# A change to a kernel

A Trainium2 kernel in Tile. Each change is traced through the code before it is run; then its result is given, and at the end why.

## The inputs

From the reference program:

~~~python
D_MODEL = 1024
BATCH = 1
SEQ = 512
DEPTH = 1
PLE_DIM = 256
D_MIX = D_MODEL
CONV_WIDTH = D_MIX // 2
CONV_HEADS = 8
POOL_WIDTH = D_MIX - CONV_WIDTH
POOL_WINDOWS = (2, 4, 8, 16)
POOL_GROUP = POOL_WIDTH // len(POOL_WINDOWS)
IN_PROJ_WIDTH = 3 * CONV_WIDTH + POOL_WIDTH
CONV_K = 3
PEER_HEADS = 8
PEER_QDIM = 256
PEER_HALF = PEER_QDIM // 2
N_KEYS = 128
N_EXPERTS = N_KEYS * N_KEYS
PEER_TOPK = 16
TOKEN_BLOCK = 128
EPS = 1e-6
kernel_name = "hybrid_conv_pool_peer_block"
_drawn_inputs = setup_inputs
def setup_inputs(seed: int = 0) -> dict:
    key = jax.random.key(seed)
    ks = jax.random.split(key, 20)
    f32 = jnp.float32
    def nrm(k, shape, scale):
        return jax.random.normal(k, shape, f32) * scale
    def gain(k, shape):
        return 1.0 + 0.05 * jax.random.normal(k, shape, f32)
    return {
        "x": nrm(ks[0], (BATCH, SEQ, D_MODEL), 1.0),
        "p": nrm(ks[1], (DEPTH, BATCH, SEQ, PLE_DIM), 1.0),
        "g_mix": gain(ks[2], (DEPTH, D_MODEL)),
        "w_in": nrm(ks[3], (DEPTH, D_MODEL, IN_PROJ_WIDTH), D_MODEL ** -0.5),
        "conv_w": nrm(ks[4], (DEPTH, CONV_K, CONV_WIDTH), CONV_K ** -0.5),
        "pool_w": nrm(ks[5], (DEPTH, len(POOL_WINDOWS), POOL_GROUP, POOL_GROUP), POOL_GROUP ** -0.5),
        "pool_scale": gain(ks[6], (DEPTH, POOL_WIDTH)),
        "w_o": nrm(ks[7], (DEPTH, D_MIX, D_MODEL), D_MIX ** -0.5),
        "g_ffn": gain(ks[8], (DEPTH, D_MODEL)),
        "w_q": nrm(ks[9], (DEPTH, D_MODEL, PEER_HEADS * PEER_QDIM), D_MODEL ** -0.5),
        "sub_keys": nrm(ks[10], (DEPTH, PEER_HEADS, 2, N_KEYS, PEER_HALF), PEER_HALF ** -0.5),
        "expert_u": nrm(ks[11], (DEPTH, N_EXPERTS, D_MODEL), D_MODEL ** -0.5),
        "expert_v": nrm(ks[12], (DEPTH, N_EXPERTS, D_MODEL), PEER_HEADS ** -0.5),
        "g_ple": gain(ks[13], (DEPTH, D_MODEL)),
        "w_ple_gate": nrm(ks[14], (DEPTH, D_MODEL, D_MODEL), D_MODEL ** -0.5),
        "w_ple_proj": nrm(ks[15], (DEPTH, PLE_DIM, D_MODEL), PLE_DIM ** -0.5),
        "g_final": gain(ks[16], (D_MODEL,)),
    }
def setup_inputs(seed=0):
    import zlib
    import numpy as np
    out = dict(_drawn_inputs(seed))
    spreads = {}
    factors = {'g_ple': 7.703}
    for name, (base, spread) in spreads.items():
        noise = np.random.default_rng([zlib.crc32(name.encode()), seed]).standard_normal(out[name].shape)
        drawn = base * np.exp(spread * noise) if base else spread * noise
        out[name] = __import__('jax').numpy.asarray(drawn.astype(out[name].dtype))
    for name, factor in factors.items():
        out[name] = (out[name] * factor).astype(out[name].dtype)
    return out
~~~

## The kernel

This version passes the check below.

~~~python
from contextlib import ExitStack
import concourse.bass as bass
import concourse.tile as tile
from concourse import mybir
from concourse._compat import with_exitstack
F32 = mybir.dt.float32
F32R = mybir.dt.float32r
F16 = mybir.dt.float16
I32 = mybir.dt.int32
U32 = mybir.dt.uint32
AF = mybir.ActivationFunctionType
OP = mybir.AluOpType
AX = mybir.AxisListType
P = 128
T = 512
NT = T // P
D = 1024
DC = D // P
H = 8
K = 16
NE = 128
ND = 3
TD = ND * P
TG = 32
NTG = TD // TG
OB = 8
EPS = 1e-6
GS = 2.0 ** 14
LOW = -3.0e38
WINDOWS = (2, 4, 8, 16)
PAD = 8
NB = 76
NR = 8
NG = 24
PRE = 2
SLACK = 3
AHEAD_G = 2
G_END = 6
LAG = 2
GB = 3
AHEAD = 600
LEAD = 3
OHB = 2
GGB = 2
URB = 2
G_START = 10
G_RATE1 = 0.7
RATES = (1.5, 3.3, 2.8)
MAIN_ORDER = ((ND, 0, 99), (0, 0, 99), (1, 0, 99), (2, 0, 99))
SEGS = [(0, 1, 16), (1, 1, 8), (2, 1, 5), (3, 1, 4), (4, 1, 3), (5, 3, 2), (8, 8, 1)]
NCAND = sum(n * b for _, n, b in SEGS)
@with_exitstack
def block_kernel(ctx: ExitStack, tc: tile.TileContext, x, pT_in, g_cols, w_in, conv_w, pool_w,
                 pool_scale, w_o, g_ffn, w_q, keysT, u_rows, u_blk, v_rows, g_ple, w_gate, w_proj,
                 g_final, inv_cnt, iota_rep, iota_c, ident_in, out):
    nc = tc.nc
    PS = bass.MemoryType.PSUM
    consts = ctx.enter_context(tc.tile_pool(name="consts", bufs=1))
    dram = ctx.enter_context(tc.tile_pool(name="dram", bufs=1, space=bass.MemoryType.DRAM))
    small = ctx.enter_context(tc.tile_pool(name="small", bufs=2))
    sbx = ExitStack()
    xpool = sbx.enter_context(tc.tile_pool(name="xt", bufs=1))
    sh = ExitStack()
    hpool = sh.enter_context(tc.tile_pool(name="h", bufs=1, side="right"))
    A_d = dram.tile([NE // 4, P, 4 * TD], F32, name="A_d")
    G_d = dram.tile([(NE - NG) // 4, P, NTG, 4 * TG], F32, name="G_d")
    ple_d = dram.tile([NT, P, D], F32, name="ple_d")
    h_d = dram.tile([NT, P, D], F32, name="h_d")
    h = hpool.tile([P, NT, D], F32, name="h")
    def const(name, ap, shape, dt=F32):
        c = consts.tile(shape, dt, name=name)
        nc.sync.dma_start(c, ap)
        return c
    def bcast(ap):
        return bass.AP(tensor=ap.tensor, offset=ap.offset, ap=[[0, P], [1, D]])
    iotar = consts.tile([P, 2, P, OB], F16, name="iotar")
    act = consts.tile([P, P], F32, name="act")
    eidx = consts.tile([P, P], I32, name="eidx")
    gate3 = consts.tile([P, P], F32, name="gate3")
    xrow = consts.tile([P, D], F32, name="xrow")
    def split_ld(src, hi, lo):
        nc.scalar.activation(hi, src, AF.Copy)
        nc.vector.tensor_tensor(lo, src, hi.bitcast(F32), op=OP.subtract)
    def rstd(src, scratch, parts=None):
        ss = small.tile([P, 1], F32, name="ss")
        if parts is None:
            nc.scalar.activation(scratch, src, AF.Square, accum_out=ss)
        else:
            nc.vector.tensor_tensor(ss, parts[:, 0:1], parts[:, 1:2], op=OP.add)
        ms = small.tile([P, 1], F32, name="ms")
        nc.vector.tensor_scalar(ms, ss, 1.0 / D, EPS, op0=OP.mult, op1=OP.add)
        sq = small.tile([P, 1], F32, name="sq")
        nc.scalar.activation(sq, ms, AF.Sqrt)
        r = small.tile([P, 1], F32, name="r")
        nc.vector.reciprocal(r, sq)
        t = small.tile([P, 1], F32, name="nt")
        nc.vector.tensor_tensor(t, r, r, op=OP.mult)
        nc.vector.tensor_tensor(t, t, ms, op=OP.mult)
        nc.vector.tensor_scalar(t, t, -0.5, 1.5, op0=OP.mult, op1=OP.add)
        r2 = small.tile([P, 1], F32, name="r2", bufs=4)
        nc.vector.tensor_tensor(r2, r, t, op=OP.mult)
        return r2
    def mm3(ps, lh, ll, rh, rl, start, stop):
        nc.tensor.matmul(ps, lh, rh, start=start, stop=False)
        nc.tensor.matmul(ps, lh, rl, start=False, stop=False)
        nc.tensor.matmul(ps, ll, rh, start=False, stop=stop)
    ss_ = ExitStack()
    psx = ExitStack()
    psum = psx.enter_context(tc.tile_pool(name="psA", bufs=1, space=PS))
    def xT_chunk(gi, rows, hi, lo, c):
        ps = psum.tile([P, T], F32, name="tp" if c % 2 else "g", bufs=2)
        for t in range(NT):
            nc.tensor.transpose(ps[:, t * P:(t + 1) * P], rows[t][:, c * P:(c + 1) * P], ident)
        g = gcol[:, gi, c:c + 1]
        nc.scalar.activation(hi[:, c], ps, AF.Copy, scale=g)
        nc.vector.scalar_tensor_tensor(lo[:, c], ps, g, hi[:, c].bitcast(F32), op0=OP.mult, op1=OP.subtract)
    def xT_tiles():
        return (xpool.tile([P, DC, T], F32R, name="xH"), xpool.tile([P, DC, T], F32R, name="xL"))
    st = ExitStack()
    wpool = st.enter_context(tc.tile_pool(name="w", bufs=2, side="right"))
    xsp = st.enter_context(tc.tile_pool(name="xsp", bufs=4, side="right"))
    sm = ExitStack()
    mpool = sm.enter_context(tc.tile_pool(name="mix", bufs=1, side="right"))
    wk = sm.enter_context(tc.tile_pool(name="wk", bufs=2, side="right"))
    def norm_rows(t):
        sc = xsp.tile([P, D], F32, name="xs")
        r = rstd(h[:, t], sc)
        nc.vector.tensor_scalar(sc, h[:, t], r, None, op0=OP.mult)
        return sc
    def piece_dma(w, c0):
        raw = wpool.tile([P, DC, 256], F32, name="wraw")
        nc.sync.dma_start(raw, w[:, c0:c0 + 256].rearrange("(c p) n -> p c n", p=P))
        return raw
    def piece_hl():
        return (wpool.tile([P, DC, 256], F32R, name="wH"), wpool.tile([P, DC, 256], F32R, name="wL"))
    def piece(w, c0):
        raw = piece_dma(w, c0)
        hl = piece_hl()
        split_ld(raw, *hl)
        return hl
    def projT(w, xh, xl, b):
        ps = psum.tile([P, T], F32, name="acc", bufs=4)
        for c in range(DC):
            s = slice(b * P, (b + 1) * P)
            mm3(ps, w[0][:, c, s], w[1][:, c, s], xh[:, c], xl[:, c], c == 0, c == DC - 1)
        return ps
    pT = wk.tile([P, 2, T], F32, name="pT", bufs=1)
    nc.sync.dma_start(pT, pT_in.rearrange("(c p) n -> p c n", p=P))
    wp = {}
    def ple_w(hf):
        wp[hf] = wk.tile([P, 2, 512], F32, name="wp", bufs=2)
        nc.sync.dma_start(wp[hf], w_proj[:, hf * 512:(hf + 1) * 512].rearrange("(c p) n -> p c n", p=P))
    def ple(t, hf):
        o = wk.tile([P, 512], F32, name="pleo", bufs=4)
        ps = psum.tile([P, T], F32, name="acc", bufs=4)
        for c in range(2):
            nc.tensor.matmul(ps, pT[:, c, t * P:(t + 1) * P], wp[hf][:, c], start=c == 0, stop=c == 1)
        nc.scalar.activation(o, ps, AF.Copy)
        nc.sync.dma_start(ple_d[t][:, hf * 512:(hf + 1) * 512], o)
    order = [6, 7, 2, 4, 0, 3, 5, 1]
    pieces = {}
    start = ExitStack()
    start.enter_context(tc.manual_schedule())
    warm = small.tile([P, 1], F32, name="warm")
    nc.vector.memset(warm, 1.0)
    nc.scalar.activation(warm, warm, AF.Sqrt)
    ple_w(0)
    nc.sync.dma_start(h[:, 0], x[:P])
    ident = const("ident", ident_in, [P, P])
    gcol = const("gcol", g_cols, [P, 2, DC])
    for t in range(1, NT):
        nc.sync.dma_start(h[:, t], x[t * P:(t + 1) * P])
    raw0 = piece_dma(w_in, order[0] * 256)
    raw1 = piece_dma(w_in, order[1] * 256)
    xs = []
    for t in range(NT):
        xs.append(norm_rows(t))
        if t:
            ple(t - 1, 0)
    ple(NT - 1, 0)
    cw = const("cw", conv_w, [P, 4, 3])
    psc = const("psc", pool_scale, [P, 4])
    pw = wk.tile([P, 4, P], F32, name="pw", bufs=1)
    nc.sync.dma_start(pw, pool_w.rearrange("g c d -> c g d"))
    inv = wk.tile([P, 4, T], F32, name="inv", bufs=1)
    nc.sync.dma_start(inv, bass.AP(tensor=inv_cnt.tensor, offset=inv_cnt.offset, ap=[[0, P], [T, 4], [1, T]]))
    w0, w1 = piece_hl(), piece_hl()
    pieces[order[0]], pieces[order[1]] = w0, w1
    xh, xl = xT_tiles()
    first = [psum.tile([P, T], F32, name="acc", bufs=4) for _ in range(2)]
    for c in range(DC + LEAD):
        if c < DC:
            split_ld(raw0[:, c], w0[0][:, c], w0[1][:, c])
            xT_chunk(0, xs, xh, xl, c)
        d = c - LEAD
        if d >= 0:
            split_ld(raw1[:, d], w1[0][:, d], w1[1][:, d])
            for b in range(2):
                s = slice(b * P, (b + 1) * P)
                mm3(first[b], w0[0][:, d, s], w0[1][:, d, s], xh[:, d], xl[:, d], d == 0, d == DC - 1)
    start.close()
    steps = const("steps", bass.AP(tensor=iota_c.tensor, offset=iota_c.offset,
                                   ap=[[0, P], [K * H, 3], [H, K], [1, H]]), [P, 3, K, H], F16)
    ple_w(1)
    nc.sync.dma_start(iotar.rearrange("p a b c -> p (a b c)"), bass.AP(tensor=iota_rep.tensor, offset=iota_rep.offset,
                                     ap=[[0, P], [1, 2 * P * OB]]))
    mixH = mpool.tile([P, DC, T], F32R, name="mixH")
    mixL = mpool.tile([P, DC, T], F32R, name="mixL")
    def pool_group(g, ps):
        n = PAD + T + PAD
        u = wk.tile([P, n], F32, name="pu", bufs=1)
        nc.vector.memset(u[:, :PAD], 0.0)
        nc.vector.memset(u[:, PAD + T:], 0.0)
        nc.scalar.activation(u[:, PAD:PAD + T], ps, AF.Copy)
        sa = wk.tile([P, n], F32, name="psa", bufs=1)
        sb = wk.tile([P, n], F32, name="psb", bufs=1)
        nc.vector.tensor_tensor(sa[:, 1:n], u[:, 0:n - 1], u[:, 1:n], op=OP.add)
        cur, oth, lo, hi = sa, sb, 1, n
        d = 1
        for _ in range(g):
            nlo, nhi = lo + d, hi - d
            nc.vector.tensor_tensor(oth[:, nlo:nhi], cur[:, nlo - d:nhi - d], cur[:, nlo + d:nhi + d], op=OP.add)
            cur, oth, lo, hi, d = oth, cur, nlo, nhi, d * 2
        m = wk.tile([P, T], F32, name="pm", bufs=1)
        nc.vector.tensor_tensor(m, cur[:, PAD:PAD + T], inv[:, g], op=OP.mult)
        nc.vector.tensor_tensor(m, m, u[:, PAD:PAD + T], op=OP.subtract)
        y = psum.tile([P, T], F32, name="tp", bufs=2)
        nc.tensor.matmul(y, pw[:, g], m, start=True, stop=True)
        sc = psc[:, g:g + 1]
        nc.scalar.activation(mixH[:, 4 + g], y, AF.Copy, scale=sc)
        nc.vector.scalar_tensor_tensor(mixL[:, 4 + g], y, sc, mixH[:, 4 + g].bitcast(F32), op0=OP.mult,
                                       op1=OP.subtract)
    cbuf, zbuf = {}, {}
    for k, pc in enumerate(order):
        w = pieces.pop(pc)
        if k == 0:
            pass
        elif k + 1 < len(order):
            pieces[order[k + 1]] = piece(w_in, order[k + 1] * 256)
        else:
            pieces["o0"] = piece(w_o, 0)
        for b in range(2):
            ps = projT(w, xh, xl, b) if k else first[b]
            blk = 2 * pc + b
            kind, g = divmod(blk, 4)
            if kind == 3:
                pool_group(g, ps)
            elif kind == 1:
                cbuf[g] = wk.tile([P, T], F32, name="cb")
                nc.scalar.activation(cbuf[g], ps, AF.Copy)
            elif kind == 2:
                z = wk.tile([P, T + 2], F32, name="zb", bufs=1)
                nc.vector.memset(z[:, 0:1], 0.0)
                nc.vector.memset(z[:, T + 1:], 0.0)
                nc.vector.tensor_tensor(z[:, 1:T + 1], cbuf[g], ps, op=OP.mult)
                y = wk.tile([P, T], F32, name="yb")
                nc.vector.tensor_scalar(y, z[:, 0:T], cw[:, g, 0:1], None, op0=OP.mult)
                nc.vector.scalar_tensor_tensor(y, z[:, 1:T + 1], cw[:, g, 1:2], y, op0=OP.mult, op1=OP.add)
                nc.vector.scalar_tensor_tensor(y, z[:, 2:T + 2], cw[:, g, 2:3], y, op0=OP.mult, op1=OP.add)
                zbuf[g] = y
            else:
                m = wk.tile([P, T], F32, name="cm", bufs=1)
                nc.vector.tensor_tensor(m, zbuf[g], ps, op=OP.mult)
                split_ld(m, mixH[:, g], mixL[:, g])
    corder = [4, 5, 6, 7, 0, 1, 2, 3]
    for qd in range(4):
        w = pieces.pop("o%d" % qd)
        if qd < 3:
            pieces["o%d" % (qd + 1)] = piece(w_o, (qd + 1) * 256)
        else:
            pieces["q0"] = piece(w_q, 0)
        for t in range(NT):
            ps = psum.tile([P, T], F32, name="acc", bufs=4)
            ts = slice(t * P, (t + 1) * P)
            for ci, c in enumerate(corder):
                mm3(ps[:, :256], mixH[:, c, ts], mixL[:, c, ts], w[0][:, c], w[1][:, c], ci == 0, ci == DC - 1)
            hs = h[:, t, qd * 256:(qd + 1) * 256]
            nc.vector.tensor_tensor(hs, hs, ps[:, :256], op=OP.add)
    for t in range(NT):
        ple(t, 1)
    sm.close()
    ub = sbx.enter_context(tc.tile_pool(name="ub", reuse_waits="tile", bufs=3))
    tk = ss_.enter_context(tc.tile_pool(name="tk", bufs=1, reuse_waits="tile"))
    wk = st.enter_context(tc.tile_pool(name="wk2", bufs=2, side="right", reuse_waits="tile"))
    keys = wk.tile([P, 2 * H, P], F32, name="keys", bufs=1)
    nc.sync.dma_start(keys, keysT)
    for t in range(NT):
        nc.sync.dma_start(h_d[t], h[:, t])
    xs = [norm_rows(t) for t in range(NT)]
    xh, xl = xT_tiles()
    for c in range(DC):
        xT_chunk(1, xs, xh, xl, c)
    gfb = xsp.tile([P, D], F32, name="xs")
    nc.sync.dma_start(gfb, bcast(g_ffn))
    nc.vector.tensor_tensor(xrow, xs[ND], gfb, op=OP.mult)
    def topk_tasks(t):
        d = {}
        def head(hd, s2):
            if hd == 0:
                d["v"] = tk.tile([P, 2, H, K], F32, name="tv", bufs=NT)
                d["i"] = tk.tile([P, 2, H, K], U32, name="ti", bufs=NT)
            for p in range(2):
                s = s2[:, p, :]
                v, ix = d["v"][:, p, hd], d["i"][:, p, hd]
                tmp = tk.tile([P, P], F32, name="ttmp", bufs=2)
                nc.vector.max(v[:, 0:8], s)
                nc.vector.match_replace(tmp, v[:, 0:8], s, LOW)
                nc.vector.max(v[:, 8:16], tmp)
                nc.vector.max_index(ix[:, 0:8], v[:, 0:8], s)
                nc.vector.max_index(ix[:, 8:16], v[:, 8:16], tmp)
        def cands():
            f = tk.tile([P, 2, K, H], F16, name="tf")
            nc.vector.tensor_copy(f, d["i"].rearrange("p a h k -> p a k h"))
            df = tk.tile([P, 2, K, H], F16, name="tdf", bufs=2)
            nc.vector.tensor_copy(df[:, :, 0], f[:, :, 0])
            nc.vector.tensor_tensor(df[:, :, 1:], f[:, :, 1:], f[:, :, :K - 1], op=OP.subtract)
            d["df"] = df
            d["cv"] = tk.tile([P, H, NCAND], F32, name="tcv")
            src, off = d["v"], 0
            for a0, na, nb in SEGS:
                o = d["cv"][:, :, off:off + na * nb].rearrange("p h (a b) -> p h a b", b=nb)
                nc.vector.tensor_tensor(
                    o, src[:, 0, :, a0:a0 + na, None].to_broadcast([P, H, na, nb]),
                    src[:, 1, :, None, 0:nb].to_broadcast([P, H, na, nb]), op=OP.add)
                off += na * nb
            d["ts"] = tk.tile([P, H, K], F32, name="tts")
            d["pos"] = tk.tile([P, H, K], U32, name="tpos")
        def second(hd):
            c = d["cv"][:, hd]
            v, ix = d["ts"][:, hd], d["pos"][:, hd]
            tmp = tk.tile([P, NCAND], F32, name="tt50", bufs=2)
            nc.vector.max(v[:, 0:8], c)
            nc.vector.match_replace(tmp, v[:, 0:8], c, LOW)
            nc.vector.max(v[:, 8:16], tmp)
            nc.vector.max_index(ix[:, 0:8], v[:, 0:8], c)
            nc.vector.max_index(ix[:, 8:16], v[:, 8:16], tmp)
        def soft():
            ts = d["ts"]
            nc.vector.tensor_tensor(ts, ts, d["mx"].to_broadcast([P, H, K]), op=OP.subtract)
            nc.scalar.activation(ts, ts, AF.Exp)
            sm = tk.tile([P, H], F32, name="tsm")
            nc.vector.tensor_reduce(sm, ts, axis=AX.X, op=OP.add)
            nc.vector.reciprocal(sm, sm)
            if t < ND:
                nc.vector.tensor_scalar(sm, sm, GS, None, op0=OP.mult)
                d["g"] = tk.tile([P, P], F32, name="tg")
            else:
                d["g"] = gate3
            nc.vector.tensor_tensor(d["g"].rearrange("p (k h) -> p h k", h=H), ts,
                                    sm[:, :, None].to_broadcast([P, H, K]), op=OP.mult)
        def premax():
            d["mx"] = tk.tile([P, H, 1], F32, name="tmx")
            nc.vector.tensor_copy(d["mx"], d["ts"][:, :, 0:1])
            d["pf"] = tk.tile([P, K, H], F16, name="tpf")
            nc.vector.tensor_copy(d["pf"], d["pos"].rearrange("p h k -> p k h"))
        sh4 = [P, K, K, H]
        def reached(pos, n):
            c = tk.tile(sh4, F16, name="tcmp")
            nc.vector.tensor_tensor(c, pos[:, None].to_broadcast(sh4), steps[:, n, :, None].to_broadcast(sh4),
                                    op=OP.is_ge)
            return c
        def total(c, w, o):
            m = tk.tile(sh4, F16, name="tmul")
            nc.vector.tensor_tensor(m, c, w[:, :, None].to_broadcast(sh4), op=OP.mult)
            n = K // 2
            while n > 1:
                nc.vector.tensor_tensor(m[:, :n], m[:, :n], m[:, n:2 * n], op=OP.add)
                n //= 2
            nc.vector.tensor_tensor(o, m[:, 0], m[:, 1], op=OP.add)
        def decode_i():
            d["ij"] = tk.tile([P, 2, K, H], F16, name="tij16")
            c = reached(d["pf"], 0)
            total(c, d["df"][:, 0], d["ij"][:, 0])
            off = tk.tile([P, K, H], F16, name="toff")
            total(c, steps[:, 1], off)
            nc.vector.tensor_tensor(off, d["pf"], off, op=OP.subtract)
            d["off"] = off
        def decode_j():
            total(reached(d["off"], 2), d["df"][:, 1], d["ij"][:, 1])
        def finish():
            ij = tk.tile([P, 2, P], F32, name="tij")
            nc.vector.tensor_copy(ij, d["ij"].rearrange("p a k h -> p a (k h)"))
            if t == ND:
                nc.vector.scalar_tensor_tensor(eidx, ij[:, 0], float(NE), ij[:, 1], op0=OP.mult, op1=OP.add)
                return
            ps = psum.tile([P, T], F32, name="tp", bufs=2)
            for n, src in enumerate((ij[:, 0], ij[:, 1], d["g"])):
                nc.tensor.transpose(ps[:, n * P:(n + 1) * P], src, ident)
            tr = gb.tile([P, 4, P], F16, name="tr")
            nc.vector.tensor_copy(tr[:, 0:3].rearrange("p a b -> p (a b)"), ps[:, :3 * P])
            nc.vector.tensor_tensor(tr[:, 3], ps[:, 2 * P:3 * P], tr[:, 2], op=OP.subtract)
            d["tr"] = tr
        def onehot(b):
            tr = d["tr"]
            s = slice(b * OB, (b + 1) * OB)
            sh = [P, P, OB]
            oh = gb.tile([P, 2] + sh[1:], F16, name="oh", bufs=OHB)
            gg = gb.tile([P, 2] + sh[1:], F16, name="gg", bufs=GGB)
            sh = [P, 2] + sh[1:]
            nc.vector.tensor_tensor(oh, iotar, tr[:, 0:2, None, s].to_broadcast(sh),
                                    op=OP.is_equal)
            nc.vector.tensor_tensor(gg, oh[:, 0:1].to_broadcast(sh), tr[:, 2:4, None, s].to_broadcast(sh),
                                    op=OP.mult)
            if b % (TG // OB) == 0:
                d["st"] = gb.tile([P, NE - NG, TG], F32, name="stage")
            for q in range(OB // 4):
                ps = psum.tile([P, T], F32, name="g", bufs=2)
                for j in range(4):
                    n = q * 4 + j
                    o = ps[:, j * P:(j + 1) * P]
                    nc.tensor.matmul(o, oh[:, 1, :, n], gg[:, 0, :, n], start=True, stop=False)
                    nc.tensor.matmul(o, oh[:, 1, :, n], gg[:, 1, :, n], start=False, stop=True)
                c0 = (b * OB + q * 4) % TG
                t0 = t * P + b * OB + q * 4
                pv = ps.rearrange("p (t i) -> p t i", t=4)
                nc.scalar.activation(gres[:, :, t0:t0 + 4].rearrange("p i t -> p t i"), pv[:, :, :NG], AF.Copy,
                                     scale=1.0 / GS)
                nc.scalar.activation(d["st"][:, :, c0:c0 + 4].rearrange("p i t -> p t i"), pv[:, :, NG:], AF.Copy,
                                     scale=1.0 / GS)
            if (b + 1) % (TG // OB) == 0:
                tg = (t * P + b * OB) // TG
                nc.scalar.dma_start(G_d[:, :, tg].rearrange("g p n -> p g n"),
                                    d["st"].rearrange("p (g i) t -> p g (i t)", i=4))
        heads[t] = head
        tasks = [(2.2, cands)]
        tasks += [(0.65, lambda hd=hd: second(hd)) for hd in range(H)]
        tasks.append((0.3, premax))
        tasks.append((6.2, decode_i))
        tasks.append((3.6, decode_j))
        tasks.append((1.0, soft))
        tasks.append((1.5, finish))
        if t < ND:
            tasks += [(2.3, lambda b=b: onehot(b)) for b in range(P // OB)]
        return tasks
    heads = {}
    lists = {t: topk_tasks(t) for t in range(NT)}
    for hd in range(H):
        w = pieces.pop("q%d" % hd)
        if hd + 1 < H:
            pieces["q%d" % (hd + 1)] = piece(w_q, (hd + 1) * 256)
        qb = []
        for b in range(2):
            ps = projT(w, xh, xl, b)
            qs = wk.tile([P, T], F32, name="cb" if b else "yb")
            nc.scalar.activation(qs, ps, AF.Copy)
            qb.append(qs)
        sh_ = wk.tile([P, NT, 2, P], F32, name="s", bufs=3)
        for tp in range(2):
            ps = psum.tile([P, T], F32, name="tp", bufs=2)
            for ti in range(2):
                for b in range(2):
                    t = 2 * tp + ti
                    o = (2 * ti + b) * P
                    nc.tensor.matmul(ps[:, o:o + P], qb[b][:, t * P:(t + 1) * P], keys[:, 2 * hd + b],
                                     start=True, stop=True)
            nc.scalar.activation(sh_[:, 2 * tp:2 * tp + 2],
                                 ps.rearrange("p (t b k) -> p t b k", t=2, b=2), AF.Copy)
        for t in (ND, 0, 1, 2):
            heads[t](hd, sh_[:, t])
    st.close()
    sh.close()
    gat = ctx.enter_context(tc.tile_pool(name="gat", side="right", reuse_waits="tile", bufs=GB))
    phr = ExitStack()
    grp = phr.enter_context(tc.tile_pool(name="grp", bufs=1, side="right", reuse_waits="tile"))
    gres = grp.tile([P, NG, TD], F32, name="gres")
    a4p = phr.enter_context(tc.tile_pool(name="a4p", side="right", reuse_waits="tile", bufs=-(-NR // 4)))
    phg = ExitStack()
    gb = phg.enter_context(tc.tile_pool(name="gb", side="right", reuse_waits="tile", bufs=2))
    def fetch(table, k):
        g = gat.tile([P, D], F32, name="gr")
        nc.gpsimd.indirect_dma_start(out=g, out_offset=None, in_=table,
                                     in_offset=bass.IndirectOffsetOnAxis(ap=eidx[:, k:k + 1], axis=0))
        return g
    accs = {}
    done = [0]
    rows = {}
    def gather(n=1, pin=False):
        for _ in range(n):
            k = done[0]
            if k >= 2 * P:
                return
            done[0] += 1
            for kk in range(k, min(k + AHEAD_G, 2 * P)):
                if kk not in rows:
                    rows[kk] = fetch(u_rows if kk < P else v_rows, kk % P)
            g = rows[k]
            if k < P:
                ins = nc.vector.scalar_tensor_tensor(g, g, 1.0, xrow, op0=OP.mult, op1=OP.mult,
                                                     accum_out=act[:, k:k + 1])
            else:
                accg = accs["g"]
                ins = nc.vector.scalar_tensor_tensor(accg, g, gate3[:, k - P:k - P + 1], accg, op0=OP.mult,
                                                     op1=OP.add)
            if pin:
                tc.keep_in_program_order(ins)
            if k == P - 1:
                nc.sync.dma_start(xrow, h_d[ND])
                nc.scalar.activation(act, act, AF.Gelu_apprx_tanh)
                nc.vector.tensor_tensor(gate3, gate3, act, op=OP.mult)
    ublk, vblk, wblk = {}, {}, {}
    def u_dma(i):
        if i < NE:
            raw = ub.tile([P, DC, P], F32, name="uraw", bufs=URB)
            nc.sync.dma_start(raw, u_blk[i])
            ublk[i] = [raw, None, None]
    def u_h(i):
        if i < NE:
            ublk[i][1] = ub.tile([P, DC, P], F32R, name="uH")
            nc.scalar.activation(ublk[i][1], ublk[i][0], AF.Copy)
    def u_l(i):
        if i < NE:
            raw, uh, _ = ublk[i]
            ublk[i][2] = ub.tile([P, DC, P], F32R, name="uL")
            nc.vector.tensor_tensor(ublk[i][2], raw, uh.bitcast(F32), op=OP.subtract)
    def v_dma(n):
        if n < NE:
            i = (n + NB - NR) % NE
            raw = vb.tile([P, D], F32, name="vraw")
            nc.sync.dma_start(raw, v_rows[i * P:(i + 1) * P])
            vblk[n] = [raw, None, None]
    def v_h(n):
        if n < NE:
            vblk[n][1] = vb.tile([P, D], F32R, name="vH")
            nc.scalar.activation(vblk[n][1], vblk[n][0], AF.Copy)
    def v_l(n):
        if n < NE:
            raw, vh, _ = vblk[n]
            vblk[n][2] = vb.tile([P, D], F32R, name="vL")
            nc.vector.tensor_tensor(vblk[n][2], raw, vh.bitcast(F32), op=OP.subtract)
    def score(ps, i):
        _, uh, ul = ublk.pop(i)
        for c in range(DC):
            mm3(ps[:, :TD], uh[:, c], ul[:, c], xh[:, c, :TD], xl[:, c, :TD], c == 0, c == DC - 1)
    main = []
    for t, n0, n1 in MAIN_ORDER:
        main += lists[t][n0:n1]
    total_m = sum(c for c, _ in main)
    mi = 0
    spent = 0.0
    quads = {}
    def prep_u(i):
        u_dma(i)
        with tc.high_priority(AHEAD):
            u_h(i)
            u_l(i)
    prep_u(0)
    prep_u(1)
    for i in range(NB):
        prep_u(i + 2)
        if i % 4 == 0:
            a4 = a4p.tile([P, 4, NTG, TG], F32, name="a4")
            quads[i // 4] = a4
        ps = psum.tile([P, T], F32, name="acc", bufs=4)
        score(ps, i)
        nc.scalar.activation(a4[:, i % 4].rearrange("p g t -> p (g t)"), ps[:, :TD], AF.Gelu_apprx_tanh)
        if i % 4 == 3 and i < NB - NR:
            nc.scalar.dma_start(A_d[i // 4], a4.rearrange("p a g t -> p (a g t)"))
        while mi < len(main) and spent < (i + 1) * total_m / (NB - SLACK):
            spent += main[mi][0]
            main[mi][1]()
            mi += 1
        gather(max(0, int((i + 1 - G_START) * G_RATE1) - done[0]), True)
    phg.close()
    psx.close()
    ss_.close()
    vs = ExitStack()
    vb = vs.enter_context(tc.tile_pool(name="vb", reuse_waits="tile", bufs=3))
    wq = vs.enter_context(tc.tile_pool(name="wq", reuse_waits="tile", bufs=2))
    psum = ctx.enter_context(tc.tile_pool(name="psB", bufs=1, space=PS, reuse_waits="tile"))
    acc = {}
    accs["g"] = xrow
    pools, glob = {}, {}
    NF = NE - NB
    NS = NR + NF
    WQ = {}
    def new_quad(q):
        wh = wq.tile([P, 4, TD], F32R, name="wH")
        wl = wq.tile([P, 4, TD], F32R, name="wL")
        if 4 * q < NR:
            aq = quads[(NB - NR) // 4 + q]
        else:
            aq = wq.tile([P, 4, NTG, TG], F32, name="aq")
        WQ[q] = aq, wh, wl
        if 4 * q >= NS:
            nc.sync.dma_start(aq.rearrange("p i g t -> p (i g t)"), A_d[q - NS // 4])
    def load_g(q):
        if NG <= 4 * q < NE:
            gq = pools["gq"].tile([P, NTG, 4, TG], F32, name="gq", bufs=2)
            nc.sync.dma_start(gq.rearrange("p g i t -> p (g i t)"),
                              G_d[q - NG // 4].rearrange("p g n -> p (g n)"))
            glob[q] = gq
    def w_mult(n):
        q, j = divmod(n, 4)
        aq = WQ[q][0]
        g = gres[:, n].rearrange("p (g t) -> p g t", t=TG) if n < NG else glob[q][:, :, j, :]
        nc.vector.tensor_tensor(aq[:, j], aq[:, j], g, op=OP.mult)
    def w_h(n):
        aq, wh, _ = WQ[n // 4]
        nc.scalar.activation(wh[:, n % 4], aq[:, n % 4].rearrange("p g t -> p (g t)"), AF.Copy)
    def w_l(n):
        aq, wh, wl = WQ[n // 4]
        nc.vector.tensor_tensor(wl[:, n % 4], aq[:, n % 4].rearrange("p g t -> p (g t)"),
                                wh[:, n % 4].bitcast(F32), op=OP.subtract)
    def mix(n, ts):
        (_, vh, vl), (_, wh, wl) = vblk[n], WQ[n // 4]
        for t in ts:
            s0 = slice(t * P, (t + 1) * P)
            for hf in range(2):
                s1 = slice(hf * 512, (hf + 1) * 512)
                mm3(acc[t][hf], wh[:, n % 4, s0], wl[:, n % 4, s0], vh[:, s1], vl[:, s1], n == 0, n == NE - 1)
    def acts(n):
        ps = psum.tile([P, T], F32, name="u", bufs=2)
        score(ps, n + NB - NR)
        return ps
    def gelu(n, ps):
        aq = WQ[n // 4][0] if n // 4 in WQ else quads[(NB - NR + n) // 4]
        nc.scalar.activation(aq[:, n % 4].rearrange("p g t -> p (g t)"), ps[:, :TD],
                             AF.Gelu_apprx_tanh)
    rate = [0.0]
    def quota(r):
        rate[0] += r
        n = int(rate[0])
        rate[0] -= n
        return n
    wg_h = {}
    def wg(hf, c):
        if hf == 0:
            return wg_h["H"][:, c], wg_h["L"][:, c]
        return wg_h[c // 2][:, c % 2], wg_h[4 + c // 2][:, c % 2]
    def gate_dma(c):
        if c == 0:
            wg_h["H"] = xpool.tile([P, DC, 512], F32R, name="xH")
            wg_h["L"] = xpool.tile([P, DC, 512], F32R, name="xL")
            for n, tag in enumerate(["uraw"] * 2 + ["uH"] * 3 + ["uL"] * 3):
                wg_h[n] = ub.tile([P, 2, 512], F32R, name=tag, bufs=URB if tag == "uraw" else 3)
        raw = tl.tile([P, D], F32, name="tH", bufs=2)
        nc.sync.dma_start(raw, w_gate[c * P:(c + 1) * P])
        wg_h["r", c] = raw
    def gate_split(c):
        raw = wg_h["r", c]
        for hf in range(2):
            split_ld(raw[:, hf * 512:(hf + 1) * 512], *wg(hf, c))
    ms = ExitStack()
    ms.enter_context(tc.manual_schedule())
    def u_of(n):
        return n + NB - NR
    for n in range(3):
        v_dma(n)
    u_dma(NB + 2)
    u_dma(NB + 3)
    new_quad(0)
    if NR % 4 == 0:
        new_quad(NR // 4)
    for n in range(2):
        v_h(n)
        w_mult(n)
        w_h(n)
        v_l(n)
        w_l(n)
        v_dma(n + 3)
    heldU = {}
    for m in range(PRE):
        heldU[m] = acts(NR + m)
        if m == 0:
            for t in range(ND):
                acc[t] = [psum.tile([P, T], F32, name="o%d%d" % (t, hf)) for hf in range(2)]
        u_h(NB + m + 2)
        u_l(NB + m + 2)
        u_dma(NB + m + 4)
        gelu(NR + m, heldU[m])
    LAST = 3
    left = None
    for n in range(NE - LAST):
        m = n + LAG
        i = n - NS
        if m < NR:
            r = RATES[0]
        elif m < NG:
            r = RATES[1]
        elif m < NS:
            r = RATES[2]
        else:
            if left is None:
                left = 2 * P - done[0]
            r = left / (NE - NS - G_END) if i < NE - NS - G_END else 2 * P
        q = quota(r)
        if n + 4 == NG:
            phr.close()
            pools["gq"] = ctx.enter_context(tc.tile_pool(name="gq", side="right", reuse_waits="tile", bufs=2))
            tl = ctx.enter_context(tc.tile_pool(name="tl", bufs=1, side="right", reuse_waits="tile"))
            gpb = tl.tile([P, D], F32, name="gpb")
            gfin = tl.tile([P, D], F32, name="gfin")
        if m % 4 == 0:
            if m // 4 not in WQ and 4 * (m // 4) < NS:
                new_quad(m // 4)
            qn = m // 4 + 1
            if n + 4 >= NG:
                for k in (m // 4, qn):
                    if k not in glob:
                        load_g(k)
            if 4 * qn >= NS and qn not in WQ and 4 * qn < NE:
                new_quad(qn)
        fu = NR + PRE <= m < NS
        if fu:
            ps = acts(m)
            u_h(u_of(m) + 2)
        if not fu and m < NE:
            w_mult(m)
        gather(q >= 1)
        if fu:
            u_l(u_of(m) + 2)
            u_dma(u_of(m) + 4)
        v_h(n + 2)
        if not fu and m < NE:
            w_h(m)
        gather(q >= 2)
        v_l(n + 2)
        v_dma(n + 5)
        if not fu and m < NE:
            w_l(m)
        gather(max(0, q - 2))
        if fu:
            gelu(m, ps)
            w_mult(m)
            w_h(m)
            w_l(m)
        mix(n, range(ND))
        if 16 <= i < 48 and i % 4 == 0:
            gate_dma((i - 16) // 4)
        if 17 <= i < 49 and i % 4 == 1:
            gate_split((i - 16) // 4)
        if i == 48:
            nc.sync.dma_start(gpb, bcast(g_ple))
            nc.sync.dma_start(gfin, bcast(g_final))
    v_h(NE - 1)
    v_l(NE - 1)
    for m in range(NE - LAST + LAG, NE):
        w_mult(m)
        w_h(m)
        w_l(m)
    ms.close()
    HS = [slice(0, 512), slice(512, 1024)]
    st_t = {}
    def tail_pre(t):
        pl = vb.tile([P, D], F32, name="vraw")
        nc.sync.dma_start(pl, ple_d[t])
        h3 = accs["g"]
        if t < ND:
            h3 = gat.tile([P, D], F32, name="gr")
            nc.sync.dma_start(h3, h_d[t])
            for hf in range(2):
                nc.vector.tensor_tensor(h3[:, HS[hf]], h3[:, HS[hf]], acc[t][hf], op=OP.add)
        xn = pools["gq"].tile([P, D], F32, name="gq", bufs=2)
        r = rstd(h3, xn)
        hi = tl.tile([P, DC, P], F32R, name="tH", bufs=2)
        lo = tl.tile([P, DC, P], F32R, name="tL", bufs=2)
        for hf in range(2):
            nc.vector.scalar_tensor_tensor(xn[:, HS[hf]], h3[:, HS[hf]], r, gpb[:, HS[hf]], op0=OP.mult, op1=OP.mult)
            ps = psum.tile([P, T], F32, name="u", bufs=2)
            for c in range(4):
                cc = hf * 4 + c
                nc.tensor.transpose(ps[:, c * P:(c + 1) * P], xn[:, cc * P:(cc + 1) * P], ident)
            hs = hi[:, hf * 4:hf * 4 + 4].rearrange("p a b -> p (a b)")
            nc.scalar.activation(hs, ps, AF.Copy)
            nc.vector.tensor_tensor(lo[:, hf * 4:hf * 4 + 4].rearrange("p a b -> p (a b)"), ps,
                                    hs.bitcast(F32), op=OP.subtract)
        st_t[t] = pl, h3, hi, lo
    def tail_post(t, bank):
        pl, h3, hi, lo = st_t[t]
        sg = wq.tile([P, D], F32, name="aq")
        ss = small.tile([P, 2], F32, name="ss2")
        ot = pools["gq"].tile([P, D], F32, name="gq", bufs=2)
        for hf in range(2):
            s = HS[hf]
            ps = psum.tile([P, T], F32, name=bank % hf, bufs=2 if bank == "u" else 1)
            for c in range(DC):
                mm3(ps, hi[:, c], lo[:, c], *wg(hf, c), c == 0, c == DC - 1)
            nc.scalar.activation(sg[:, s], ps, AF.Sigmoid)
            nc.vector.tensor_tensor(sg[:, s], sg[:, s], pl[:, s], op=OP.mult)
            nc.vector.tensor_tensor(sg[:, s], sg[:, s], h3[:, s], op=OP.add)
            nc.scalar.activation(ot[:, s], sg[:, s], AF.Square, accum_out=ss[:, hf:hf + 1])
        r = rstd(None, None, ss)
        for hf in range(2):
            nc.vector.scalar_tensor_tensor(ot[:, HS[hf]], sg[:, HS[hf]], r, gfin[:, HS[hf]], op0=OP.mult, op1=OP.mult)
            nc.sync.dma_start(out[t * P:(t + 1) * P, HS[hf]], ot[:, HS[hf]])
    def last(t):
        for n in range(NE - LAST, NE):
            mix(n, [t])
    last(0)
    tail_pre(ND)
    last(1)
    tail_pre(0)
    last(2)
    tail_post(ND, "o0%d")
    tail_pre(1)
    tail_post(0, "o1%d")
    tail_pre(2)
    tail_post(1, "o2%d")
    tail_post(2, "o0%d")
    vs.close()
    sbx.close()
_ARGS = ["x", "pT", "g_cols", "w_in", "conv_w", "pool_w", "pool_scale", "w_o", "g_ffn", "w_q", "keysT", "u_rows",
         "u_blk", "v_rows", "g_ple", "w_gate", "w_proj", "g_final", "inv_cnt", "iota_rep", "iota_c", "ident"]
def kernel(**inputs):
    import numpy as np
    import concourse.bacc as bacc
    from concourse.bass_utils import run_bass_kernel_spmd
    a = {k: np.asarray(v) for k, v in inputs.items()}
    f = np.float32
    def cols(v, n):
        return v.reshape(n, P).T
    tpos = np.arange(T)
    starts = np.cumsum([0] + [b for _, n, b in SEGS for _ in range(n)])[:K]
    inv = np.stack([f(1) / (np.minimum(tpos + w // 2, T) - np.maximum(tpos - w // 2, 0)).astype(f) for w in WINDOWS])
    arr = {
        "x": a["x"][0],
        "pT": a["p"][0, 0].T,
        "g_cols": np.stack([cols(a["g_mix"][0], DC), cols(a["g_ffn"][0], DC)], axis=1),
        "w_in": a["w_in"][0],
        "conv_w": a["conv_w"][0].reshape(3, 4, P).transpose(2, 1, 0),
        "pool_w": a["pool_w"][0],
        "pool_scale": cols(a["pool_scale"][0], 4),
        "w_o": a["w_o"][0],
        "g_ffn": a["g_ffn"][0],
        "w_q": a["w_q"][0],
        "keysT": a["sub_keys"][0].transpose(3, 0, 1, 2).reshape(P, 2 * H, P),
        "u_rows": a["expert_u"][0],
        "u_blk": a["expert_u"][0].reshape(NE, P, DC, P).transpose(0, 3, 2, 1),
        "v_rows": a["expert_v"][0],
        "g_ple": a["g_ple"][0],
        "w_gate": a["w_ple_gate"][0],
        "w_proj": a["w_ple_proj"][0],
        "g_final": a["g_final"],
        "inv_cnt": inv,
        "iota_rep": np.repeat(np.concatenate([(np.arange(P) + NB - NR) % P, np.arange(P)]).astype(np.float16), OB),
        "iota_c": np.repeat(np.stack([starts, np.diff(starts, prepend=0), np.arange(K)]).astype(np.float16), H, axis=1),
        "ident": np.eye(P, dtype=f),
    }
    nc = bacc.Bacc("TRN2", target_bir_lowering=False, num_devices=1)
    arrays, args = {}, []
    for n in _ARGS:
        v = np.ascontiguousarray(arr[n])
        arrays["in_" + n] = v
        args.append(nc.dram_tensor("in_" + n, v.shape, mybir.dt.from_np(v.dtype), kind="ExternalInput").ap())
    args.append(nc.dram_tensor("out_0", (T, D), F32, kind="ExternalOutput").ap())
    with tile.TileContext(nc, schedule_with_timeline_sim=True) as tc:
        block_kernel(tc, *args)
    r = run_bass_kernel_spmd(nc, [arrays], core_ids=[0])
    return r.results[0]["out_0"].reshape(1, T, D)
~~~

## The check

Each version is built for the chip and then run in the instruction-level simulator with its race detector on. The run must end, and the outputs must be finite and agree with the reference within bounds. A version can fail by a data race, a semaphore race, a deadlock, NaN or inf, wrong values, a read of memory that it has not written, or a refusal by the build. The simulator fills memory that was never written with NaN and refuses most reads of bytes that still belong to an earlier tile. Tile gives a tile its slot at its first write; tiles of one tag take their slots in the order in which the code first writes them, while other ready work may be reordered; a deadlock over slots is found when the kernel is built.

## Change 1, to the kernel above

~~~diff
--- before.py
+++ after.py
@@ -81,25 +81,23 @@
     def split_ld(src, hi, lo):
         nc.scalar.activation(hi, src, AF.Copy)
         nc.vector.tensor_tensor(lo, src, hi.bitcast(F32), op=OP.subtract)
-    def rstd(src, scratch, parts=None):
-        ss = small.tile([P, 1], F32, name="ss")
-        if parts is None:
-            nc.scalar.activation(scratch, src, AF.Square, accum_out=ss)
-        else:
-            nc.vector.tensor_tensor(ss, parts[:, 0:1], parts[:, 1:2], op=OP.add)
-        ms = small.tile([P, 1], F32, name="ms")
-        nc.vector.tensor_scalar(ms, ss, 1.0 / D, EPS, op0=OP.mult, op1=OP.add)
+    def rsqrt(ms):
         sq = small.tile([P, 1], F32, name="sq")
         nc.scalar.activation(sq, ms, AF.Sqrt)
         r = small.tile([P, 1], F32, name="r")
         nc.vector.reciprocal(r, sq)
         t = small.tile([P, 1], F32, name="nt")
-        nc.vector.tensor_tensor(t, r, r, op=OP.mult)
-        nc.vector.tensor_tensor(t, t, ms, op=OP.mult)
+        nc.vector.scalar_tensor_tensor(t, r, ms, r, op0=OP.mult, op1=OP.mult)
         nc.vector.tensor_scalar(t, t, -0.5, 1.5, op0=OP.mult, op1=OP.add)
         r2 = small.tile([P, 1], F32, name="r2", bufs=4)
         nc.vector.tensor_tensor(r2, r, t, op=OP.mult)
         return r2
+    def rstd(src, scratch):
+        ss = small.tile([P, 1], F32, name="ss")
+        nc.scalar.activation(scratch, src, AF.Square, accum_out=ss)
+        ms = small.tile([P, 1], F32, name="ms")
+        nc.vector.tensor_scalar(ms, ss, 1.0 / D, EPS, op0=OP.mult, op1=OP.add)
+        return rsqrt(ms)
     def mm3(ps, lh, ll, rh, rl, start, stop):
         nc.tensor.matmul(ps, lh, rh, start=start, stop=False)
         nc.tensor.matmul(ps, lh, rl, start=False, stop=False)
@@ -161,7 +159,7 @@
     pieces = {}
     start = ExitStack()
     start.enter_context(tc.manual_schedule())
-    warm = small.tile([P, 1], F32, name="warm")
+    warm = consts.tile([P, 1], F32, name="warm")
     nc.vector.memset(warm, 1.0)
     nc.scalar.activation(warm, warm, AF.Sqrt)
     ple_w(0)
@@ -640,6 +638,21 @@
         raw = wg_h["r", c]
         for hf in range(2):
             split_ld(raw[:, hf * 512:(hf + 1) * 512], *wg(hf, c))
+    HS = [slice(0, 512), slice(512, 1024)]
+    QS = [slice(0, 512), slice(512, 768), slice(768, 1024)]
+    st_t, fin_t = {}, {}
+    def tail_norm(t):
+        h3 = accs["g"]
+        if t < ND:
+            h3 = gat.tile([P, D], F32, name="gr")
+            nc.sync.dma_start(h3, h_d[t])
+            for hf in range(2):
+                nc.vector.tensor_tensor(h3[:, HS[hf]], h3[:, HS[hf]], acc[t][hf], op=OP.add)
+        xn = pools["gq"].tile([P, D], F32, name="gq", bufs=2)
+        r = rstd(h3, xn)
+        for hf in range(2):
+            nc.vector.scalar_tensor_tensor(xn[:, HS[hf]], h3[:, HS[hf]], r, gpb[:, HS[hf]], op0=OP.mult, op1=OP.mult)
+        st_t[t] = h3, xn
     ms = ExitStack()
     ms.enter_context(tc.manual_schedule())
     def u_of(n):
@@ -724,6 +737,15 @@
             w_mult(m)
             w_h(m)
             w_l(m)
+        if n == NE - LAST - 1:
+            for k in range(n + LAG + 1, NE):
+                w_mult(k)
+                w_h(k)
+                w_l(k)
+            for k in range(n + 3, NE):
+                v_h(k)
+                v_l(k)
+            tail_norm(ND)
         mix(n, range(ND))
         if 16 <= i < 48 and i % 4 == 0:
             gate_dma((i - 16) // 4)
@@ -732,30 +754,13 @@
         if i == 48:
             nc.sync.dma_start(gpb, bcast(g_ple))
             nc.sync.dma_start(gfin, bcast(g_final))
-    v_h(NE - 1)
-    v_l(NE - 1)
-    for m in range(NE - LAST + LAG, NE):
-        w_mult(m)
-        w_h(m)
-        w_l(m)
-    ms.close()
-    HS = [slice(0, 512), slice(512, 1024)]
-    st_t = {}
-    def tail_pre(t):
+    def tail_T(t):
+        h3, xn = st_t[t]
         pl = vb.tile([P, D], F32, name="vraw")
         nc.sync.dma_start(pl, ple_d[t])
-        h3 = accs["g"]
-        if t < ND:
-            h3 = gat.tile([P, D], F32, name="gr")
-            nc.sync.dma_start(h3, h_d[t])
-            for hf in range(2):
-                nc.vector.tensor_tensor(h3[:, HS[hf]], h3[:, HS[hf]], acc[t][hf], op=OP.add)
-        xn = pools["gq"].tile([P, D], F32, name="gq", bufs=2)
-        r = rstd(h3, xn)
         hi = tl.tile([P, DC, P], F32R, name="tH", bufs=2)
         lo = tl.tile([P, DC, P], F32R, name="tL", bufs=2)
         for hf in range(2):
-            nc.vector.scalar_tensor_tensor(xn[:, HS[hf]], h3[:, HS[hf]], r, gpb[:, HS[hf]], op0=OP.mult, op1=OP.mult)
             ps = psum.tile([P, T], F32, name="u", bufs=2)
             for c in range(4):
                 cc = hf * 4 + c
@@ -765,38 +770,65 @@
             nc.vector.tensor_tensor(lo[:, hf * 4:hf * 4 + 4].rearrange("p a b -> p (a b)"), ps,
                                     hs.bitcast(F32), op=OP.subtract)
         st_t[t] = pl, h3, hi, lo
-    def tail_post(t, bank):
+    def tail_gate(t, bank, parts, obuf):
         pl, h3, hi, lo = st_t[t]
         sg = wq.tile([P, D], F32, name="aq")
-        ss = small.tile([P, 2], F32, name="ss2")
-        ot = pools["gq"].tile([P, D], F32, name="gq", bufs=2)
-        for hf in range(2):
-            s = HS[hf]
-            ps = psum.tile([P, T], F32, name=bank % hf, bufs=2 if bank == "u" else 1)
+        o_ = wq.tile([P, D], F32, name=obuf)
+        ss = small.tile([P, 3], F32, name="ss2")
+        m0 = None
+        for n, s in enumerate(parts):
+            hf, o = divmod(s.start, 512)
+            w = s.stop - s.start
+            ps = psum.tile([P, T], F32, name=bank % hf if o == 0 else "u", bufs=1 if o == 0 else 2)[:, :w]
             for c in range(DC):
-                mm3(ps, hi[:, c], lo[:, c], *wg(hf, c), c == 0, c == DC - 1)
+                wh, wl = wg(hf, c)
+                mm3(ps, hi[:, c], lo[:, c], wh[:, o:o + w], wl[:, o:o + w], c == 0, c == DC - 1)
+            yield
             nc.scalar.activation(sg[:, s], ps, AF.Sigmoid)
+            if n == len(parts) - 1 == 2:
+                nc.scalar.activation(warm, warm, AF.Sqrt)
             nc.vector.tensor_tensor(sg[:, s], sg[:, s], pl[:, s], op=OP.mult)
             nc.vector.tensor_tensor(sg[:, s], sg[:, s], h3[:, s], op=OP.add)
-            nc.scalar.activation(ot[:, s], sg[:, s], AF.Square, accum_out=ss[:, hf:hf + 1])
-        r = rstd(None, None, ss)
-        for hf in range(2):
-            nc.vector.scalar_tensor_tensor(ot[:, HS[hf]], sg[:, HS[hf]], r, gfin[:, HS[hf]], op0=OP.mult, op1=OP.mult)
-            nc.sync.dma_start(out[t * P:(t + 1) * P, HS[hf]], ot[:, HS[hf]])
+            nc.scalar.activation(ps, sg[:, s], AF.Square, accum_out=ss[:, n:n + 1])
+            nc.vector.tensor_tensor(o_[:, s], sg[:, s], gfin[:, s], op=OP.mult)
+            m1 = small.tile([P, 1], F32, name="ms3", bufs=6)
+            if n == 0:
+                nc.vector.tensor_scalar(m1, ss[:, 0:1], 1.0 / D, EPS, op0=OP.mult, op1=OP.add)
+            else:
+                nc.vector.scalar_tensor_tensor(m1, ss[:, n:n + 1], 1.0 / D, m0, op0=OP.mult, op1=OP.add)
+            m0 = m1
+        fin_t[t] = o_, m0
+    def tail_out(t):
+        o_, ms_ = fin_t[t]
+        r = rsqrt(ms_)
+        nc.vector.tensor_scalar(o_[:, HS[0]], o_[:, HS[0]], r, None, op0=OP.mult)
+        nc.sync.dma_start(out[t * P:(t + 1) * P, HS[0]], o_[:, HS[0]])
+        if t < ND - 1 or t == ND:
+            nc.vector.tensor_scalar(o_[:, HS[1]], o_[:, HS[1]], r, None, op0=OP.mult)
+            nc.sync.dma_start(out[t * P:(t + 1) * P, HS[1]], o_[:, HS[1]])
+        else:
+            nc.scalar.activation(o_[:, HS[1]], o_[:, HS[1]], AF.Copy, scale=r)
+            nc.scalar.dma_start(out[t * P:(t + 1) * P, HS[1]], o_[:, HS[1]])
     def last(t):
         for n in range(NE - LAST, NE):
             mix(n, [t])
     last(0)
-    tail_pre(ND)
     last(1)
-    tail_pre(0)
+    tail_norm(0)
+    tail_T(ND)
     last(2)
-    tail_post(ND, "o0%d")
-    tail_pre(1)
-    tail_post(0, "o1%d")
-    tail_pre(2)
-    tail_post(1, "o2%d")
-    tail_post(2, "o0%d")
+    tail_norm(1)
+    tail_T(0)
+    tail_norm(2)
+    order = [ND, 0, 1, 2]
+    for k, t in enumerate(order):
+        for n, _ in enumerate(tail_gate(t, "o%d%%d" % (k % 3), QS if k == 3 else HS, "wL" if k < 2 else "wH")):
+            if n == 0 and k:
+                tail_out(order[k - 1])
+            if n == 1 and k < 2:
+                tail_T(order[k + 2])
+    tail_out(2)
+    ms.close()
     vs.close()
     sbx.close()
 _ARGS = ["x", "pT", "g_cols", "w_in", "conv_w", "pool_w", "pool_scale", "w_o", "g_ffn", "w_q", "keysT", "u_rows",
~~~

### Trace

1. Hunks in order.
 - `rstd` loses `parts` and calls new `rsqrt(ms)`; t becomes one `scalar_tensor_tensor`.
 - `warm` moves from `small` to `consts`.
 - `HS`, `QS` and `tail_norm` appear before the `ms` block; tags gr, gq, small.
 - At `n == NE - LAST - 1`, before `mix`: w and v work for block 127, and `tail_norm(ND)`.
 - `ms.close()` moves behind the whole tail, so the tail is under `manual_schedule`.
 - `tail_pre` becomes `tail_T` (tags vraw, tH, tL, u). `tail_post` becomes generator `tail_gate` (tags aq, wL/wH, ss2, ms3, banks o and u) plus `tail_out`. The final order changes.

2. `rsqrt`: `(t, r, ms, r, mult, mult)` gives (r·ms)·r, which is the former r·r·ms up to rounding. `ms` is a [P,1] fp32 pointer scalar in SBUF, and all inputs lie on 128 partitions from 0. Start quadrants are equal, so the Trainium skill's rule on two SBUF inputs in different quadrants is kept.

3. `warm`: written by `nc.vector.memset(warm, 1.0)`, then Sqrt gives 1. In `tail_gate` it is read and rewritten with 1. The consts pool stays open, so the bytes still belong to it.

4. Space. With 32-byte padding, small goes from 18 to 22 units (576 to 704) and consts gains 32, reaching 11200. Sum for the query phase:
 - left: consts 11200, small 704, xt 32768, ub 32768, tk 24640 = 102080.
 - right: h 16384, w 49152, xs 16384, keys 8192, cb and yb 8192, s 12288 = 110592.
 - Total 212672 against about 212,800.
 For the mixing phase: 11904 + 65536 + vb 36864 + wq 36864 = 151168; gat 12288, gres 36864, a4p 12288 = 61440; total 212608. The u phase is 208576 and the start phase 210784. All fit, the tightest by only about 150 bytes.

5. Early block at n=124. The loop has m=126, so w_mult, w_h and w_l of 126 are done, and `v_h(n + 2)` did 126. `range(n + LAG + 1, NE)` is {127}; `range(n + 3, NE)` is {127}. No block is skipped or done twice. wH/wL of quad 31 exist since m=124.

6. Which slot does vH of 127 get? vb has three bufs, and 124, 125 and 126 are all live, since `mix(124)` comes after the block. In the old code `v_h(NE - 1)` followed mix(124). Now ACT's `v_h(127)` waits for PE's mix(124), later in the text. Does mix(124) wait on anything behind v_h(127)? It reads vH/vL 124 (made at n=122) and wH/wL of quad 31, slice 0 (made at m=124). It writes acc, whose order is with PE alone. So with each engine's queue in program order PE reaches mix(124), frees both vH and vL 124, and ACT and DVE go on. There is no cycle between queues. A cycle would exist only if `manual_schedule` fixed one order over all engines; its body is not printed, and the rest of the section never needs such a forward wait.

7. `tail_norm(ND)` at n=124: are the gathers finished? NS=60, i=64; at i≥62 `r` is 2P, so all rows are drained by n=122 at the latest. It is clear.

8. Remaining norms. last(0) completes acc[0] before `tail_norm(0)`, last(1) before norm(1), last(2) before norm(2). xn(1) needs xn(ND)'s slot, whose last reader is tail_T(ND), issued earlier. xn(2) needs xn(0)'s, after tail_T(0). h3 for 0, 1, 2 fills three gr slots, all gathers done.

9. `tail_T`: `h3, xn = st_t[t]` meets a two-tuple for each t, since each T runs once after its norm. tH: T(1) runs at k=0, n=1, when both parts' matmuls of ND have been emitted, so ND's hi/lo slot can be released. T(2) at k=1, n=1 similarly follows block 0. vraw: pl for ND, 0, 1 use three slots; pl(2) takes ND's, whose last read was in k=0's second part. Those are emitted by then.

10. Generator order. After the last yield the loop asks again, so the final part's Sigmoid and `fin_t[t] = o_, m0` run before the next k. `tail_out(order[k - 1])` at n=0 therefore finds its entry. With k=3, QS yields three times and `k < 2` blocks further T calls; then `tail_out(2)`.

11. Banks. k=0 uses o00/o01, whose acc[0] was read by tail_norm(0); k=1 o1, k=2 o2, each after its norm. k=3: starts 0, 512, 768 give (0,0), (1,0), (1,256): o00, o01, u. Six o tags plus two u slots are eight banks. Square writes `ps`, fp32 in PSUM, legal for ScalarE by the Trainium skill; Sigmoid read it before on the same engine, and no other engine has work on that bank. The weight slice `wh[:, 256:512]` matches columns 768..1023.

12. o_: wL for ND and 0, wH for 1 and 2, two slots each, 4096 of 6144 bytes. Quad 30's slot is free after mix(123), and 31's after last(2), which precedes k=0. sg in aq follows w_l(127). No o_ slot is reused while its output DMA is outstanding.

13. Values. m0 is ss0/D+EPS, then adds ss1/D (and ss2/D), so the sum covers 1024 columns. o_ = sg·gfin, times r in `tail_out`: equal to the old result. ms3 has six bufs; at most two blocks' values are live together. The final ACT Copy with `scale=r` covers HS[1], DVE HS[0], and all four row blocks are written. Rebinding `order` comes after its earlier uses.

14. Weighing. The riskiest access is `v_h(127)` before `mix(n, range(ND))` with three vH slots; it closes if manual scheduling is an order per engine, because mix(124) needs only data made at n=122. A deadlock at build is the remaining doubt, then space. Forecast: it should pass.

Verdict before the run: it passes the check (chance of passing: 64 in 100).

### Result

The version passed the check.

## Why change 1 passed

A near version deadlocked:

~~~text
DeadlockException: Deadlock detected!
Tile vraw_13376 (needed by I-13377, InstDMACopy from kernel.py::744) is waiting for a slot of tag 'vraw' (without tag= or offset=, a tile's tag is its name) of pool 'vb' (bufs=3); all of that tag's slots are held by vraw_13228, vraw_13298, vraw_13354.
If the tiles on a line above must be live at the same time, raise bufs= for their tag or give some of them another tag.
  line 875, in kernel: with tile.TileContext(nc, schedule_with_timeline_sim=True) as tc:
~~~

From that version to this one (the hunks that bear on the fault; one other is left out):

~~~diff
--- before.py
+++ after.py
@@ -639,4 +639,19 @@
         for hf in range(2):
             split_ld(raw[:, hf * 512:(hf + 1) * 512], *wg(hf, c))
+    HS = [slice(0, 512), slice(512, 1024)]
+    QS = [slice(0, 512), slice(512, 768), slice(768, 1024)]
+    st_t, fin_t = {}, {}
+    def tail_norm(t):
+        h3 = accs["g"]
+        if t < ND:
+            h3 = gat.tile([P, D], F32, name="gr")
+            nc.sync.dma_start(h3, h_d[t])
+            for hf in range(2):
+                nc.vector.tensor_tensor(h3[:, HS[hf]], h3[:, HS[hf]], acc[t][hf], op=OP.add)
+        xn = pools["gq"].tile([P, D], F32, name="gq", bufs=2)
+        r = rstd(h3, xn)
+        for hf in range(2):
+            nc.vector.scalar_tensor_tensor(xn[:, HS[hf]], h3[:, HS[hf]], r, gpb[:, HS[hf]], op0=OP.mult, op1=OP.mult)
+        st_t[t] = h3, xn
     ms = ExitStack()
     ms.enter_context(tc.manual_schedule())
@@ -731,29 +755,8 @@
             nc.sync.dma_start(gpb, bcast(g_ple))
             nc.sync.dma_start(gfin, bcast(g_final))
-    v_h(NE - 1)
-    v_l(NE - 1)
-    for m in range(NE - LAST + LAG, NE):
-        w_mult(m)
-        w_h(m)
-        w_l(m)
-    HS = [slice(0, 512), slice(512, 1024)]
-    QS = [slice(0, 512), slice(512, 768), slice(768, 1024)]
-    st_t, fin_t = {}, {}
-    def tail_norm(t):
+    def tail_T(t):
+        h3, xn = st_t[t]
         pl = vb.tile([P, D], F32, name="vraw")
         nc.sync.dma_start(pl, ple_d[t])
-        h3 = accs["g"]
-        if t < ND:
-            h3 = gat.tile([P, D], F32, name="gr")
-            nc.sync.dma_start(h3, h_d[t])
-            for hf in range(2):
-                nc.vector.tensor_tensor(h3[:, HS[hf]], h3[:, HS[hf]], acc[t][hf], op=OP.add)
-        xn = pools["gq"].tile([P, D], F32, name="gq", bufs=2)
-        r = rstd(h3, xn)
-        for hf in range(2):
-            nc.vector.scalar_tensor_tensor(xn[:, HS[hf]], h3[:, HS[hf]], r, gpb[:, HS[hf]], op0=OP.mult, op1=OP.mult)
-        st_t[t] = pl, h3, xn
-    def tail_T(t):
-        pl, h3, xn = st_t[t]
         hi = tl.tile([P, DC, P], F32R, name="tH", bufs=2)
         lo = tl.tile([P, DC, P], F32R, name="tL", bufs=2)
@@ -768,26 +771,26 @@
                                     hs.bitcast(F32), op=OP.subtract)
         st_t[t] = pl, h3, hi, lo
-    def tail_gate(t, bank, parts):
+    def tail_gate(t, bank, parts, obuf):
         pl, h3, hi, lo = st_t[t]
         sg = wq.tile([P, D], F32, name="aq")
-        sq = wq.tile([P, D], F32, name="wH")
+        o_ = wq.tile([P, D], F32, name=obuf)
         ss = small.tile([P, 3], F32, name="ss2")
+        m0 = None
         for n, s in enumerate(parts):
             hf, o = divmod(s.start, 512)
             w = s.stop - s.start
-            if o == 0:
-                bk = psum.tile([P, T], F32, name=bank % hf)
-            ps = bk[:, :w] if n < 2 else psum.tile([P, T], F32, name="u", bufs=2)[:, :w]
+            ps = psum.tile([P, T], F32, name=bank % hf if o == 0 else "u", bufs=1 if o == 0 else 2)[:, :w]
             for c in range(DC):
                 wh, wl = wg(hf, c)
                 mm3(ps, hi[:, c], lo[:, c], wh[:, o:o + w], wl[:, o:o + w], c == 0, c == DC - 1)
+            yield
             nc.scalar.activation(sg[:, s], ps, AF.Sigmoid)
-            if n == len(parts) - 1:
+            if n == len(parts) - 1 == 2:
                 nc.scalar.activation(warm, warm, AF.Sqrt)
             nc.vector.tensor_tensor(sg[:, s], sg[:, s], pl[:, s], op=OP.mult)
             nc.vector.tensor_tensor(sg[:, s], sg[:, s], h3[:, s], op=OP.add)
-            nc.scalar.activation(sq[:, s], sg[:, s], AF.Square, accum_out=ss[:, n:n + 1])
-            nc.vector.tensor_tensor(sg[:, s], sg[:, s], gfin[:, s], op=OP.mult)
-            m1 = small.tile([P, 1], F32, name="ms3", bufs=4)
+            nc.scalar.activation(ps, sg[:, s], AF.Square, accum_out=ss[:, n:n + 1])
+            nc.vector.tensor_tensor(o_[:, s], sg[:, s], gfin[:, s], op=OP.mult)
+            m1 = small.tile([P, 1], F32, name="ms3", bufs=6)
             if n == 0:
                 nc.vector.tensor_scalar(m1, ss[:, 0:1], 1.0 / D, EPS, op0=OP.mult, op1=OP.add)
@@ -795,34 +798,34 @@
                 nc.vector.scalar_tensor_tensor(m1, ss[:, n:n + 1], 1.0 / D, m0, op0=OP.mult, op1=OP.add)
             m0 = m1
-        fin_t[t] = sg, m0
+        fin_t[t] = o_, m0
     def tail_out(t):
-        sg, ms_ = fin_t[t]
+        o_, ms_ = fin_t[t]
         r = rsqrt(ms_)
-        ot = pools["gq"].tile([P, D], F32, name="gq", bufs=2)
-        nc.vector.tensor_scalar(ot[:, HS[0]], sg[:, HS[0]], r, None, op0=OP.mult)
-        nc.sync.dma_start(out[t * P:(t + 1) * P, HS[0]], ot[:, HS[0]])
-        nc.scalar.activation(ot[:, HS[1]], sg[:, HS[1]], AF.Copy, scale=r)
-        nc.scalar.dma_start(out[t * P:(t + 1) * P, HS[1]], ot[:, HS[1]])
+        nc.vector.tensor_scalar(o_[:, HS[0]], o_[:, HS[0]], r, None, op0=OP.mult)
+        nc.sync.dma_start(out[t * P:(t + 1) * P, HS[0]], o_[:, HS[0]])
+        if t < ND - 1 or t == ND:
+            nc.vector.tensor_scalar(o_[:, HS[1]], o_[:, HS[1]], r, None, op0=OP.mult)
+            nc.sync.dma_start(out[t * P:(t + 1) * P, HS[1]], o_[:, HS[1]])
+        else:
+            nc.scalar.activation(o_[:, HS[1]], o_[:, HS[1]], AF.Copy, scale=r)
+            nc.scalar.dma_start(out[t * P:(t + 1) * P, HS[1]], o_[:, HS[1]])
     def last(t):
         for n in range(NE - LAST, NE):
             mix(n, [t])
-    tail_norm(ND)
     last(0)
-    tail_T(ND)
     last(1)
     tail_norm(0)
+    tail_T(ND)
     last(2)
+    tail_norm(1)
     tail_T(0)
-    tail_norm(1)
     tail_norm(2)
-    tail_gate(ND, "o0%d", HS)
-    tail_T(1)
-    tail_out(ND)
-    tail_gate(0, "o1%d", HS)
-    tail_T(2)
-    tail_out(0)
-    tail_gate(1, "o2%d", HS)
-    tail_out(1)
-    tail_gate(2, "o0%d", QS)
+    order = [ND, 0, 1, 2]
+    for k, t in enumerate(order):
+        for n, _ in enumerate(tail_gate(t, "o%d%%d" % (k % 3), QS if k == 3 else HS, "wL" if k < 2 else "wH")):
+            if n == 0 and k:
+                tail_out(order[k - 1])
+            if n == 1 and k < 2:
+                tail_T(order[k + 2])
     tail_out(2)
     ms.close()
~~~

The easiest place to break is the `vraw` tag with three slots, where four `pl` rows must pass. `tail_T` allocates `pl`, and its calls are `tail_T(ND)`, `tail_T(0)`, then `tail_T(order[k + 2])` at `n == 1`. At k=0 this is block 1, the third slot. At k=1 it is block 2, after the generator of ND has been run out, so both reads `sg[:, s], pl[:, s]` of ND are already issued and its slot comes free.

The near version allocated `pl` in `tail_norm` and called all four norms before `tail_gate(ND, "o0%d", HS)`. The message shows a fourth `vraw` DMA waiting with three tiles holding every slot. These are likely the rows of ND, 0 and 1, with block 2 waiting. ND's row is released only by DVE multiplies in its gate. Those stand behind block 2's norm on DVE, which needs `h_d[2]`, issued on the sync queue behind the blocked DMA. That closes the cycle, and the build finds it.

The rule comes from the message and the code: under `manual_schedule`, a slot's release must not stand behind the instruction that needs it. The early `v_h(k)` waits for the later `mix(124)` on another queue. PE needs nothing behind that wait, so it is no cycle.

The trace in hindsight. The forecast was right. Step 9 decided it: "pl(2) takes ND's, whose last read was in k=0's second part" is the exact protection that the near version lacked. Step 6 closed the other slot risk, since vH/vL 124 and w slice 124 are made at n=122. The sums of step 4 recount to 212672, 212608, 208576 and 210784 bytes, all under about 212,800. Step 6, and with it step 14, left open whether `manual_schedule` fixes one order over all engines, because its body is not printed. The pass settles that the build accepts this wait on a later PE instruction, and that the space fits. Chip behaviour is not run.

To carry over. When a tail is reordered under a manual schedule, count for each tag the allocations issued before the first holder's last read or write. With more of them than `bufs`, check whether that read or write stands, on its queue or through a data wait, behind the blocked write.
